# Two-layer transformer with feed-forward blocks, four attention mixers and RMS norms

A Trainium2 kernel in raw Bass, and a series of changes to it. Each change is traced through the code, then its result is given.

Each of two layers runs a gated feed-forward block, four attention mixers of four heads each in the order C, A, B, D, and a second feed-forward block, on 512 tokens of width 1024. SP streams weight blocks into `raw[0]` and `raw[1]`; ScalarE writes each panel's high part, VectorE subtracts to get the low part, and TensorE sums three products per panel in PSUM. In attention the engines work on neighbouring heads: TensorE forms scores, VectorE adds a table and takes row limits, ScalarE exponentiates, TensorE turns the probabilities, and VectorE and ScalarE copy them out before the values are weighed. ScalarE also loads the rotary and bias tables into `tab[0]` and `tab[1]` by DMA. Order between engines comes from counting semaphores whose wait targets in the layer loop are a per-layer stride times `l` plus a position in the layer; `s_full` alone has no stride there and is cleared after the heads of each layer.

## The inputs

The reference program's inputs, by name, type and shape:

~~~text
x: float32 [1, 512, 1024]
norm_ffn1: float32 [2, 1024]
ffn1_gate: float32 [2, 1024, 2816]
ffn1_up: float32 [2, 1024, 2816]
ffn1_down: float32 [2, 2816, 1024]
norm_mix: float32 [2, 1024]
w_in: float32 [2, 1024, 2724]
forget_bias: float32 [2, 4]
mla_q_norm: float32 [2, 256]
mla_kv_norm: float32 [2, 128]
w_uq: float32 [2, 256, 384]
w_ukv: float32 [2, 128, 512]
w_out: float32 [2, 1024, 1024]
norm_ffn2: float32 [2, 1024]
ffn2_gate: float32 [2, 1024, 2816]
ffn2_up: float32 [2, 1024, 2816]
ffn2_down: float32 [2, 2816, 1024]
norm_final: float32 [1024]
~~~

## The kernel

This version passes the check below. Parts that the changes do not touch are left out, as marked.

~~~python
from contextlib import ExitStack
import numpy as np
import concourse.bass as bass
from concourse import mybir
F32 = mybir.dt.float32
F32R = mybir.dt.float32r
ALU = mybir.AluOpType
ACT = mybir.ActivationFunctionType
P = 128
D = 1024
T = 512
DEPTH = 2
KD = D // P
QT = T // P
HD = 64
G = 4
HW = G * HD
FF = 256 * (-(-(8 * D) // (3 * 256)))
KF = FF // P
Q_RANK, KV_RANK, ROPE = D // 4, D // 8, HD // 2
EPS = 1e-6
NEG = -1e30
BIG = 3e38
SCALE = HD ** -0.5
SCALE_MLA = (HD + ROPE) ** -0.5
AQ, AK, AV, BQ, BK, BV = (HW * i for i in range(6))
BF = 6 * HW
CQ = BF + G
CKV = CQ + Q_RANK
CKR = CKV + KV_RANK
DQ = CKR + ROPE
DK, DV = DQ + HW, DQ + 2 * HW
BLK = 256
GU_STEPS = FF // BLK
DN_K = (8, 8, KF - 16)
DN_PAIRS = D // BLK
DN_STEPS = 3 * DN_PAIRS // 2
FFN_STEPS = GU_STEPS + DN_STEPS
MIX_STEPS = 8
LAYER_STEPS = 2 * FFN_STEPS + MIX_STEPS
MIX0, FFN2 = FFN_STEPS, FFN_STEPS + MIX_STEPS
MIX_OUTS = 30
U_FFN1, U_MIX, U_LQ, U_LKV = 0, 1, 2, 3
U_VT = {"C": 4, "A": 6, "B": 10, "D": 14}
U_OT = {"C": 8, "A": 12, "B": 16, "D": 18}
U_FFN2 = 20
LAYER_USES = 21
NORMS = 5
N_FFN1, N_MIX, N_LQ, N_LKV, N_FFN2 = range(NORMS)
LAYER_X = 3 * KD
ORDER = "CABD"
ROWS = {"A": 0, "B": 2, "C": 4, "D": 6}
HEADS = 4 * G
SLOT_PANELS = {
# ... lines 55 to 58 left out
SLOT_VT = {3: "A", 7: "B", 11: "D"}
SLOT_OT = {6: "C", 10: "A", 14: "B", 18: "D"}
DEST = {(1, 0): "qA0", (1, 1): "qA1", (2, 0): "kA0", (2, 1): "kA1", (2, 2): "vA0", (2, 3): "vA1",
        (3, 0): "qB0", (3, 1): "qB1", (3, 2): "kB0", (3, 3): "kB1", (4, 0): "vB0", (4, 1): "vB1",
        (4, 2): "qD0", (4, 3): "qD1", (5, 0): "kD0", (5, 1): "kD1", (5, 2): "vD0", (5, 3): "vD1"}
MIX_COLS = {(1, 0): AQ, (2, 0): AK, (2, 1): AV, (3, 0): BQ, (3, 1): BK, (4, 0): BV, (4, 1): DQ,
            (5, 0): DK, (5, 1): DV}
TRI = [P * i * (i + 1) // 2 for i in range(QT + 1)]
TRT = [sum(T - P * j for j in range(k)) for k in range(QT)]
def mix_out(s, p, o=0):
    base = {0: 0, 1: 4}.get(s, 14 + 4 * (s - 2))
    if s == 1:
        return base + {0: 0, 1: 1, 2: 2, 3: 6}[p] + o
    return base + p
def head_out(n):
    return ORDER[n // G], n % G
def raw_dmas(slot, s):
    return s + 1 + (slot == 1) * (s >= MIX0) + (s >= MIX0 + 1)
def build(nc, a, out):
    ctx = ExitStack()
    with ctx:
        def sb(name, shape, dt=F32):
            return ctx.enter_context(nc.sbuf_tensor(name, shape, dt))
        def sem(name):
            return ctx.enter_context(nc.semaphore(name))
        x = sb("x", [P, KD, T])
        xg_hi = sb("xg_hi", [P, KD, T], F32R)
        xg_lo = sb("xg_lo", [P, KD, T], F32R)
        raw = [sb(f"raw{r}", [P, KD * BLK]) for r in range(2)]
        hi = [sb(f"panel_hi{p}", [P, 8 * P], F32R) for p in range(4)]
        lo = [sb(f"panel_lo{p}", [P, 8 * P], F32R) for p in range(4)]
# ... lines 90 to 92 left out
        sel = sb("sel", [P, G, P], F32R)
        dec = sb("dec", [P, T], F32R)
        tab = [sb(f"tab{j}", [P, T]) for j in range(2)]
        causal = sb("causal", [P, T])
# ... lines 97 to 107 left out
        def at(name, offset, shape, dt=F32):
            return nc.alloc_sbuf_tensor_at(name, shape, dt, offset=start + 4 * offset)
        x_rows = at("x_rows", 0, [P, QT, D])
        y_rows = at("y_rows", 0, [P, QT, D])
# ... lines 112 to 133 left out
        QKV = {"C": (q1, k1, v1), "B": (q1, k1, v1), "A": (q2, k2, v2), "D": (q2, k2, v2)}
        k_misc = at("k_misc", o1 + 14 * T, [P, T])
        k_rot = at("k_rot", o1 + 15 * T, [P, T])
        bank = [ctx.enter_context(nc.psum_tensor(f"bank{b}", [P, T], F32)) for b in range(8)]
        S_BANK, PT_BANK, O_BANK, SMALL = (2, 3), (4, 5), bank[6], bank[7]
# ... lines 139 to 190 left out
        block = ctx.enter_context(nc.Block())
        def rawv(r, k, lo_col, n):
            return raw[r][:, 0:k * BLK].rearrange("p (k c) -> p k c", c=BLK)[:, :, lo_col:lo_col + n]
        def pan(buf, k, n=P):
            return buf[:, 0:k * n].rearrange("p (k c) -> p k c", c=n)
        def pieces(s, p):
            r, half = p // 2, P * (p % 2)
            if MIX0 <= s < FFN2:
# ... lines 199 to 204 left out
                if m == 1 and p >= 2:
# ... lines 206 to 211 left out
                    H = ROPE // 2
# ... lines 213 to 218 left out
            k = KD if d < 0 else DN_K[(2 * d + r) % 3]
            return [((0, P, k), rawv(r, k, half, P))]
        def place(buf, how, k=KD):
            if how[0] == "h":
                _, kq, c0, w, j0, j1 = how
                full = buf[:, 0:kq * 2 * HW].rearrange("p (k c) -> p k c", k=kq)[:, :, c0:c0 + G * w]
                return full.rearrange("p k (h c) -> p k h c", h=G)[:, :, :, j0:j1]
            k = how[2] if len(how) == 3 else k
            return pan(buf, k)[:, :, how[0]:how[1]]
        def each_piece(how, dst, src):
            if how[0] == "h":
                return [(dst(how)[:, k], src[:, k]) for k in range(how[1])]
            return [(dst(how), src)]
        @block.sync
        def _(sp):
# ... lines 234 to 245 left out
            sp.dma_start(ident[:], a["c_ident"]).then_inc(consts_in, 16)
            sp.dma_start(sel_col[:], a["c_sel"]).then_inc(consts_in, 16)
            sp.dma_start(causal[:], a["c_tables"][0]).then_inc(consts_in, 16)
            with nc.allow_non_contiguous_dma(reason="eight numbers"):
                sp.dma_start(fbias[2 * ROPE:2 * ROPE + G, :],
                             a["forget_bias"].rearrange("l g -> g l")).then_inc(consts_in, 16)
            def block_in(l, step, r, src, dst):
                sp.wait_ge(lo_ready, l * (4 * LAYER_STEPS) + step * 4 + 2 * r + 2)
                for d, s in zip(dst, src):
                    sp.dma_start(d, s).then_inc(raw_in[r], 16)
            def cols(w, l, c, n=BLK):
                tiles = w.shape[1] // P
                at_ = slice(c, c + n) if isinstance(c, int) else bass.ds(c, n)
                return w.rearrange("l (k p) n -> p (l k) n", p=P)[:, bass.ds(l * tiles, tiles), at_]
            def ffn_in(l, s0, name):
                with sp.Fori(0, GU_STEPS) as i:
                    for r, w in enumerate(("gate", "up")):
                        block_in(l, s0 + i, r, [cols(a[f"{name}_{w}"], l, i * BLK)], [rawv(r, KD, 0, BLK)])
                for b in range(3 * DN_PAIRS):
                    pair, third = b // 3, b % 3
                    src = cols(a[f"{name}_down"], l, pair * BLK)[:, 8 * third:8 * third + DN_K[third], :]
                    block_in(l, s0 + GU_STEPS + b // 2, b % 2, [src], [rawv(b % 2, DN_K[third], 0, BLK)])
            with sp.Fori(0, DEPTH) as l:
                ffn_in(l, 0, "ffn1")
                block_in(l, MIX0, 0, [cols(a["w_in"], l, CQ)], [rawv(0, KD, 0, BLK)])
                block_in(l, MIX0, 1, [cols(a["w_in"], l, CKV, KV_RANK + ROPE), cols(a["w_in"], l, BF, G)],
                         [rawv(1, KD, 0, KV_RANK + ROPE), rawv(1, KD, KV_RANK + ROPE, G)])
                block_in(l, MIX0 + 1, 0, [cols(a["w_in"], l, AQ)[:, 1:KD], cols(a["w_in"], l, AQ)[:, 0:1]],
                         [rawv(0, KD, 0, BLK)[:, 1:KD], rawv(0, KD, 0, BLK)[:, 0:1]])
                nq, nk = G * (HD + ROPE), G * 2 * HD
                block_in(l, MIX0 + 1, 1,
                         [a["w_uq"][bass.ds(l, 1)].rearrange("o (k p) n -> p (o k) n", p=P),
                          a["w_ukv"][bass.ds(l, 1)].rearrange("o p n -> p (o n)")],
                         [raw[1][:, 0:2 * nq].rearrange("p (k n) -> p k n", k=2),
                          raw[1][:, 2 * nq:2 * nq + nk]])
                for m in range(2, 6):
                    for r in range(2):
                        block_in(l, MIX0 + m, r, [cols(a["w_in"], l, MIX_COLS[m, r])], [rawv(r, KD, 0, BLK)])
                for m in range(6, 8):
                    for r in range(2):
                        block_in(l, MIX0 + m, r, [cols(a["w_out"], l, (2 * (m - 6) + r) * BLK)],
                                 [rawv(r, KD, 0, BLK)])
                ffn_in(l, FFN2, "ffn2")
            for d in range(KD):
# ... lines 290 to 293 left out
        @block.tensor
        def _(pe):
            pe.wait_ge(consts_in, 16 * 13)
            pe.transpose(SMALL[:, 0:62], gain_rows[0:62, :], ident[0:62, 0:62]).then_inc(gain_full, 1)
            pe.wait_ge(x_in, 16)
            for d in range(KD):
                if d >= 2:
                    pe.wait_ge(x_ready, d - 1)
                for q in range(QT):
                    last = pe.transpose(bank[d % 2][:, P * q:P * (q + 1)],
                                        x_rows[:, q, P * d:P * (d + 1)], ident[:])
                last.then_inc(turned, 1)
            pe.wait_ge(setup_done, 9)
            def panel_ready(l, step, p):
                pe.wait_ge(lo_ready, l * (4 * LAYER_STEPS) + step * 4 + p + 5)
            def products(dst, p, k, rhs_hi, rhs_lo, first, last, col=0, n=P, width=P, k0=0):
                w_hi, w_lo = pan(hi[p], k, width), pan(lo[p], k, width)
                for j in range(k):
                    for t, (w, v) in enumerate(((w_hi, rhs_hi), (w_hi, rhs_lo), (w_lo, rhs_hi))):
                        mm = pe.matmul(dst, w[:, j, col:col + n], v[:, k0 + j, :],
                                       start=first and j == 0 and t == 0, stop=last and j == k - 1 and t == 2)
                return mm
            def small_use(l, u):
                pe.wait_ge(small_free, l * LAYER_USES + u)
            def sum_squares(l, u, src):
                small_use(l, u)
                pe.matmul(SMALL[:], ones[:], src, start=True, stop=True).then_inc(small_full, 1)
            def ffn(l, s0, nth, use):
                def gate_up(i, first=False):
                    for p in range(4):
                        panel_ready(l, s0 + i, p)
                        if not first:
                            pe.wait_ge(gated if p < 2 else a_ready,
                                       l * (2 * KF) + (KF if s0 else 0) + i * 2 + p % 2 - 1)
                        products(bank[p][:], p, KD, xg_hi, xg_lo, True, True).then_inc(panel_used, 1)
                        if first and p == 0:
                            pe.wait_ge(sq_summed, (l * 3 + nth + 1) * (KD - 1))
                            sum_squares(l, use, act[0][:])
# ... lines 332 to 336 left out
                for b in range(3 * DN_PAIRS):
                    pair, third = b // 3, b % 3
                    for h in range(2):
                        p = 2 * (b % 2) + h
                        panel_ready(l, s0 + GU_STEPS + b // 2, p)
                        if third == 0 and pair:
                            pe.wait_ge(x_ready, l * LAYER_X + KD * (nth + 1) + 2 * pair + h - 1)
                        products(bank[4 + h][:], p, DN_K[third], a_hi, a_lo, third == 0, third == 2,
                                 k0=8 * third).then_inc(panel_used, 1)
            def project(l, m, p):
                panel_ready(l, MIX0 + m, p)
                j = mix_out(m, p)
                if m >= 6 and (m, p) > (6, 1):
                    pe.wait_ge(x_ready, l * LAYER_X + 2 * KD + 4 * (m - 6) + p - 1)
                elif m < 6 and j >= 2:
                    pe.wait_ge(out_free, l * MIX_OUTS + j - 1)
                n = 2 * ROPE + G if (m, p) == (0, 3) else P
                src = (xg_hi, xg_lo) if m < 6 else (mix_hi, mix_lo)
                products(bank[j % 2][0:n, :], p, KD, *src, True, True, n=n).then_inc(panel_used, 1)
            def up_project(l, p):
                panel_ready(l, MIX0 + 1, p)
                k0, k = (0, Q_RANK // P) if p == 2 else (Q_RANK // P, 1)
                pe.wait_ge(lat_lo_ready, l * 3 + k0 + k)
                for o in range(4):
                    j = mix_out(1, p, o)
                    pe.wait_ge(out_free, l * MIX_OUTS + j - 1)
                    mm = products(bank[j % 2][:], p, k, lat_hi, lat_lo, True, True, col=P * o, width=2 * HW, k0=k0)
                    mm.then_inc(panel_used if o == 3 else up_full, 1)
            def scores(l, n):
                mixer, h = head_out(n)
                q, k, _ = QKV[mixer]
                if mixer == "C":
                    pe.wait_ge(rope_done, l * 8 + 8)
                    pe.wait_ge(out_free, l * MIX_OUTS + mix_out(1, 3, 1) + 1)
                    r0, rows, tile = 0, HD + ROPE, h
                else:
                    keys = next(sp_ for sp_, d in DEST.items() if d == f"k{mixer}{h // 2}")
                    pe.wait_ge(out_free, l * MIX_OUTS + mix_out(*keys) + 1)
                    r0, rows, tile = HD * (h % 2), HD, h // 2
                if n == 2 * G:
                    pe.wait_ge(gate_step, l * 9 + 9)
                for i in range(QT):
                    e = 4 * n + i
                    if e >= 2:
                        pe.wait_ge(logits_ready, l * (4 * HEADS) + e - 1)
                    w = P * (i + 1)
                    dst = bank[S_BANK[i % 2]][:, 0:w]
                    if mixer == "B":
                        pe.matmul(dst, sel[r0:r0 + 36, h, :], dec[r0:r0 + 36, 0:w], start=True, stop=False)
                    pe.matmul(dst, q[r0:r0 + rows, tile, P * i:P * (i + 1)], k[r0:r0 + rows, tile, 0:w],
                              start=mixer != "B", stop=True).then_inc(s_full, 1)
            def turn_probs(l, n):
                for kt in range(QT):
                    if kt == 0:
                        pe.wait_ge(exp_ready, l * (4 * HEADS) + 4 * n + 4)
                    pe.wait_ge(pt_odd if kt % 2 else pt_even, l * (2 * HEADS) + 2 * n + kt // 2)
                    for i in range(kt, QT):
                        last = pe.transpose(bank[PT_BANK[kt % 2]][:, P * i:P * (i + 1)],
                                            prob[n % 2][:, TRI[i] + P * kt:TRI[i] + P * (kt + 1)], ident[:])
                    last.then_inc(pt_full, 1)
            def weigh_values(l, n):
                mixer, h = head_out(n)
                v = QKV[mixer][2]
                pe.wait_ge(pt_even, l * (2 * HEADS) + 2 * n + 2)
                pe.wait_ge(pt_odd, l * (2 * HEADS) + 2 * n + 2)
                if h == 0:
                    pe.wait_ge(small_free, l * LAYER_USES + U_VT[mixer] + 2)
                pe.wait_ge(o_ready, l * HEADS + n)
                for i in range(QT):
                    for kt in range(i + 1):
# ... lines 407 to 410 left out
            def turn_values(l, mixer):
                for pair in range(2):
                    if mixer == "C":
                        done = mix_out(1, 3, 2 + pair)
                    else:
                        done = mix_out(*next(k_ for k_, d in DEST.items() if d == f"v{mixer}{pair}"))
                    pe.wait_ge(out_free, l * MIX_OUTS + done + 1)
                    small_use(l, U_VT[mixer] + pair)
                    for q in range(QT):
                        last = pe.transpose(SMALL[:, P * q:P * (q + 1)], tmp[pair][:, P * q:P * (q + 1)], ident[:])
                    last.then_inc(small_full, 1)
            def turn_outputs(l, mixer):
                pe.wait_ge(o_ready, l * HEADS + G * (ORDER.index(mixer) + 1))
                for pair in range(2):
                    small_use(l, U_OT[mixer] + pair)
                    for q in range(QT):
                        last = pe.transpose(SMALL[:, P * q:P * (q + 1)],
                                            o_rows[:, q, P * pair:P * (pair + 1)], ident[:])
                    last.then_inc(small_full, 1)
# ... lines 430 to 475 left out
        def _(sc):
            def split_hi(l, s, p, step=None):
                step = s if step is None else step
                sc.wait_ge(panel_used, l * (4 * LAYER_STEPS) + step * 4 + p + 1)
                r = p // 2
                sc.wait_ge(raw_in[r], l * (16 * raw_dmas(r, LAYER_STEPS - 1)) + step * 16
                           + 16 * (raw_dmas(r, s) - s))
                for how, src in pieces(s, p):
                    for d, v in each_piece(how, lambda h_: place(hi[p], h_), src):
                        last = sc.activation(d, v, ACT.Copy)
                last.then_inc(hi_ready, 1)
            def x_tile(m, d, g):
                sc.wait_ge(x_ready, m * KD + d + 1)
                sc.activation(xg_hi[:, d, :], x[:, d, :], ACT.Copy, scale=gain[:, g]).then_inc(xg_hi_ready, 1)
                if d >= 3:
                    sc.wait_ge(sq_summed, m * (KD - 1) + d - 2)
                sc.activation((tmp[d % 2] if d else act[0])[:], x[:, d, :], ACT.Square).then_inc(sq_ready, 1)
            def norm_guess(l, n):
                c = l * NORMS + n
                use = (U_FFN1, U_MIX, U_LQ, U_LKV, U_FFN2)[n]
                sc.wait_ge(small_free, l * LAYER_USES + use + 1)
                sc.activation(tmp[1][:], tmp[0][:], ACT.Ln).then_inc(ln_done, 1)
                sc.wait_ge(ln_done, c + 1)
                sc.activation(tmp[1][:], tmp[1][:], ACT.Exp, scale=-0.5).then_inc(guess, 1)
            def ffn(l, s0, nth, nrm, after):
                def gate_up(i, following, step, first=False):
                    for p in range(4):
# ... lines 503 to 509 left out
                        else:
                            sc.wait_ge(a_ready, f)
                            sc.activation(a_hi[:, bass.ds(i * 2 + p - 2, 1), :],
                                          act[p - 2][:].unsqueeze(1), ACT.Copy).then_inc(a_hi_ready, 1)
                gate_up(0, s0, s0 + 1, first=True)
# ... lines 515 to 525 left out
            def gain_at(l, g, d):
                return bass.ds(l * (3 * KD) + g * KD + d, 1)
            def copy_pt(l, n, kt):
                sc.wait_ge(pt_full, l * (4 * HEADS) + 4 * n + kt + 1)
                if n >= 2:
                    sc.wait_ge(o_full, l * HEADS + n - 1)
                w = T - P * kt
                sc.activation(probT[n % 2][:, TRT[kt]:TRT[kt] + w], bank[PT_BANK[kt % 2]][:, P * kt:T],
                              ACT.Copy).then_inc(pt_odd, 1)
            def table_in(which, j):
                sc.dma_start(tab[j][:], a["c_tables"][which]).then_inc(tab_in[j], 16)
            def latent(l, j):
                sc.wait_ge(out_free, l * MIX_OUTS + j + 1)
                sc.activation(lat_sq[:, j, :], lat[:, j, :], ACT.Square).then_inc(lat_sq_ready, 1)
                g = l * 2 + 56 + j if j < 2 else l + 60
                sc.activation(lat_hi[:, j, :], lat[:, j, :], ACT.Copy,
                              scale=gain[:, bass.ds(g, 1)]).then_inc(lat_hi_ready, 1)
            sc.wait_ge(setup_done, 9)
            for d in range(KD):
                x_tile(0, d, slice(d, d + 1))
            with sc.Fori(0, DEPTH) as l:
                for p in range(4):
                    split_hi(l, 0, p)
                ffn(l, 0, 0, N_FFN1, True)
                table_in(1, 0)
                table_in(2, 1)
                for p in range(4):
                    split_hi(l, MIX0 + 1, p)
                    if p == 0:
                        norm_guess(l, N_MIX)
                    if p < 3:
                        latent(l, p)
                split_hi(l, MIX0 + 2, 0)
                norm_guess(l, N_LQ)
                split_hi(l, MIX0 + 2, 1)
                norm_guess(l, N_LKV)
                split_hi(l, MIX0 + 2, 2)
                split_hi(l, MIX0 + 2, 3)
                for n in range(HEADS + 3):
                    if n < HEADS:
                        for i in range(QT):
                            sc.wait_ge(logits_ready, l * (4 * HEADS) + 4 * n + i + 1)
                            pr = prob[n % 2][:, TRI[i]:TRI[i + 1]]
                            sc.activation(pr, pr, ACT.Exp, scale=-1.0, bias=neg_max[:, n % 2, i:i + 1],
                                          accum_out=row_sum[:, n % 4, i:i + 1]).then_inc(exp_ready, 1)
                        if ORDER[min(n + 2, HEADS - 1) // G] in "AD" and n + 2 < HEADS:
                            mixer, h = head_out(n + 2)
                            table_in((3 if mixer == "A" else 7) + h, n % 2)
                    if n == 1:
                        sc.wait_ge(gate_step, l * 9 + 2)
                        g_ = gate[0:G, :]
                        sc.activation(g_, g_, ACT.Exp).then_inc(gate_exp, 1)
                        sc.wait_ge(gate_exp, l * 2 + 1)
                        sc.activation(g_, g_, ACT.Ln, bias=ones[0:G, 0:1]).then_inc(gate_exp, 1)
                    if n in SLOT_OT:
                        mixer = SLOT_OT[n]
                        for pair in range(2):
                            sc.wait_ge(small_full, l * LAYER_USES + U_OT[mixer] + pair + 1)
                            sc.activation(mix_hi[:, ROWS[mixer] + pair, :], SMALL[:], ACT.Copy
                                          ).then_inc(mix_hi_ready, 1)
                    for m, p in SLOT_PANELS.get(n, []):
                        split_hi(l, MIX0 + m + 1, p)
                    if 1 <= n <= HEADS:
                        copy_pt(l, n - 1, 1)
                        copy_pt(l, n - 1, 3)
                for m in (6, 7):
                    for p in range(4):
                        split_hi(l, MIX0 + m + 1, p)
                        d = 4 * (m - 6) + p
                        x_tile(l * 3 + 2, d, gain_at(l, 2, d))
# ... lines 596 to 602 left out
        def _(po):
            def add_squares(m):
                for d in range(1, KD):
                    po.wait_ge(sq_ready, m * KD + d + 1)
                    if d > 1:
                        po.wait_ge(sq_summed, m * (KD - 1) + d - 1)
                    po.tensor_tensor(act[0][:], act[0][:], tmp[d % 2][:], ALU.add).then_inc(sq_summed, 1)
            def ffn(l, second, nth, nrm):
                with po.Fori(0, GU_STEPS) as i:
                    for j in range(2):
                        po.wait_ge(rs_ready, l * NORMS + nrm + 1)
                        po.wait_ge(silu_ready, l * (2 * KF) + (KF if second else 0) + i * 2 + j + 1)
                        po.tensor_tensor(tmp[j][:], tmp[j][:], rs[:], ALU.mult).then_inc(silu_scaled, 1)
                add_squares(l * 3 + nth + 1)
            add_squares(0)
            with po.Fori(0, DEPTH) as l:
# ... lines 619 to 621 left out
                for j in range(2):
                    po.wait_ge(out_free, l * MIX_OUTS + mix_out(1, 2, 2 + j) + 1)
                    po.wait_ge(tab_in[j], l * 80 + 16)
                    po.tensor_tensor(rot[:, j, :], rot[:, j, :], tab[j][:], ALU.mult).then_inc(rope_mul, 1)
                add_squares(l * 3 + 2)
                ffn(l, True, 2, N_FFN2)
        @block.vector
        def _(dv):
            def split_lo(l, s, p, step=None):
                step = s if step is None else step
                dv.wait_ge(hi_ready, l * (4 * LAYER_STEPS) + step * 4 + p + 1)
                for how, src in pieces(s, p):
                    for (d, v), (h_, _) in zip(each_piece(how, lambda q: place(lo[p], q), src),
                                               each_piece(how, lambda q: place(hi[p], q), src)):
                        last = dv.tensor_tensor(d, v, h_.bitcast(F32), ALU.subtract)
                last.then_inc(lo_ready, 1)
            def x_lo(nth, d, g):
                dv.wait_ge(xg_hi_ready, nth + 1)
                dv.scalar_tensor_tensor(xg_lo[:, d, :], x[:, d, :], gain[:, g], xg_hi[:, d, :].bitcast(F32),
                                        ALU.mult, ALU.subtract).then_inc(xg_lo_ready, 1)
            def x_tile(l, src, nth, d, g, half):
                dv.scalar_tensor_tensor(x[:, d, :], src[:], half, x[:, d, :], ALU.mult, ALU.add
                                        ).then_inc(x_ready, 1)
                x_lo(nth, d, g)
            def gain_at(l, g, d):
                return bass.ds(l * (3 * KD) + g * KD + d, 1)
            def norm(l, n, width, dst):
                c = l * NORMS + n
                use = (U_FFN1, U_MIX, U_LQ, U_LKV, U_FFN2)[n]
                dv.wait_ge(small_full, l * LAYER_USES + use + 1)
                dv.tensor_scalar(tmp[0][:], SMALL[:], 1.0 / width, EPS, ALU.mult, ALU.add).then_inc(small_free, 1)
                dv.wait_ge(guess, c + 1)
                dv.tensor_tensor(act[1][:], tmp[1][:], tmp[1][:], ALU.mult).then_inc(newton, 1)
                dv.wait_ge(newton, c * 2 + 1)
                dv.scalar_tensor_tensor(act[1][:], act[1][:], -0.5, tmp[0][:], ALU.mult, ALU.mult).then_inc(newton, 1)
                dv.wait_ge(newton, c * 2 + 2)
                dv.scalar_tensor_tensor(dst, act[1][:], 1.5, tmp[1][:], ALU.add, ALU.mult).then_inc(rs_ready, 1)
                dv.wait_ge(rs_ready, c + 1)
            def panel_done(l, step, p):
                dv.wait_ge(panel_used, l * (4 * LAYER_STEPS) + step * 4 + p + 5)
            def ffn(l, s0, nth, nrm, after):
                def gate_up(i, following, step, first=False):
                    for p in range(4):
# ... lines 665 to 674 left out
                        if p >= 2:
                            dv.wait_ge(a_hi_ready, f)
                            dv.tensor_tensor(a_lo[:, bass.ds(i * 2 + j, 1), :], act[j][:].unsqueeze(1),
                                             a_hi[:, bass.ds(i * 2 + j, 1), :].bitcast(F32),
                                             ALU.subtract).then_inc(a_lo_ready, 1)
                gate_up(0, s0, s0 + 1, first=True)
                with dv.Fori(1, GU_STEPS - 1) as i:
# ... lines 682 to 693 left out
            def emptied(l, o, dst, src, by):
                dv.tensor_tensor(dst, src, by, ALU.mult).then_inc(out_free, 1)
            def values_turned(l, mixer):
                for pair in range(2):
                    dv.wait_ge(small_full, l * LAYER_USES + U_VT[mixer] + pair + 1)
                    dv.tensor_copy(QKV[mixer][2][:, :, P * pair:P * (pair + 1)],
                                   SMALL[:].rearrange("p (q c) -> p q c", q=QT)).then_inc(small_free, 1)
            def latents_and_rotary_key(l):
                for p in range(4):
# ... lines 703 to 713 left out
                    else:
# ... lines 715 to 718 left out
                        for j in range(2):
                            dv.wait_ge(tab_in[j], l * 80 + 16)
                        dv.tensor_tensor(k_rot[0:ROPE, :], k_misc[0:ROPE, :], tab[0][0:ROPE, :], ALU.mult
                                         ).then_inc(rope_in, 1)
# ... lines 723 to 725 left out
                        for h in range(G):
                            dv.tensor_tensor(k1[HD:HD + ROPE, h, :], k_rot[0:ROPE, :], gate[0:ROPE, :], ALU.add
                                             ).then_inc(rope_done, 1)
            def up_projections(l):
                for p in (2, 3):
                    by, dst = lat_rs[:, p - 2, :], (q1, k1)[p - 2]
                    for o in range(4):
# ... lines 733 to 735 left out
                        else:
                            panel_done(l, MIX0 + 1, p)
                        if o < 2:
                            dv.tensor_tensor(dst[0:HD, 2 * o, :], bank[j % 2][0:HD, :], by[0:HD, :], ALU.mult)
# ... lines 740 to 742 left out
                        else:
                            emptied(l, j, tmp[o - 2][:], bank[j % 2][:], by)
                    split_lo(l, MIX0 + 2, p)
                dv.wait_ge(rope_mul, l * 2 + 2)
                for h in range(G):
                    r = slice(ROPE * h, ROPE * (h + 1))
                    dv.tensor_tensor(q1[HD:HD + ROPE, h, :], rot[r, 0, :], rot[r, 1, :], ALU.add).then_inc(rope_done, 1)
            def project(l, m, p):
                panel_done(l, MIX0 + m, p)
                name = DEST[m, p]
                pair, (q, k, _) = int(name[2]), QKV[name[1]]
                dst = {"q": q, "k": k}[name[0]][:, pair, :] if name[0] != "v" else tmp[pair][:]
                emptied(l, mix_out(m, p), dst, bank[mix_out(m, p) % 2][:], rs[:])
                split_lo(l, MIX0 + m + 1, p)
            def gates_in(l):
                dv.tensor_scalar(k_rot[0:G, :], k_misc[2 * ROPE:2 * ROPE + G, :],
                                 fbias[2 * ROPE:2 * ROPE + G, bass.ds(l, 1)], None, ALU.add).then_inc(gate_step, 1)
                dv.wait_ge(gate_step, l * 9 + 1)
                dv.scalar_tensor_tensor(gate[0:G, :], k_rot[0:G, :], -1.0, k_rot[0:G, :], ALU.mult, ALU.min
                                        ).then_inc(gate_step, 1)
            def gates_out(l):
                dv.wait_ge(gate_exp, l * 2 + 2)
                dv.scalar_tensor_tensor(k_rot[0:G, :], k_rot[0:G, :], 0.0, gate[0:G, :], ALU.min, ALU.subtract
                                        ).then_inc(gate_step, 1)
                dv.wait_ge(gate_step, l * 9 + 3)
                dv.tensor_tensor_scan(gate[0:G, :], ones[0:G, 0:1].to_broadcast([G, T]), k_rot[0:G, :], 0.0,
                                      ALU.mult, ALU.add).then_inc(gate_step, 1)
                dv.wait_ge(gate_step, l * 9 + 4)
                dv.tensor_scalar(k_rot[0:G, :], gate[0:G, :], -1.0 / SCALE, None, ALU.mult).then_inc(gate_step, 1)
                dv.wait_ge(gate_step, l * 9 + 5)
                dv.tensor_copy(dec[0:G, :], k_rot[0:G, :]).then_inc(gate_step, 1)
                dv.tensor_copy(dec[64:64 + G, :], k_rot[0:G, :]).then_inc(gate_step, 1)
                dv.wait_ge(gate_step, l * 9 + 6)
                for r in (32, 96):
                    dv.tensor_tensor(dec[r:r + G, :], k_rot[0:G, :], dec[0:G, :].bitcast(F32), ALU.subtract
                                     ).then_inc(gate_step, 1)
            def logits(l, n):
                mixer, h = head_out(n)
                table, scale = causal, SCALE_MLA if mixer == "C" else SCALE
                if mixer in "AD":
                    table = tab[n % 2]
                for i in range(QT):
                    dv.wait_ge(s_full, 4 * n + i + 1)
                    w = P * (i + 1)
                    dv.tensor_tensor_reduce(prob[n % 2][:, TRI[i]:TRI[i + 1]], bank[S_BANK[i % 2]][:, 0:w],
                                            table[:, T - w:T], -scale, BIG, ALU.add, ALU.min,
                                            neg_max[:, n % 2, i:i + 1]).then_inc(logits_ready, 1)
            def copy_pt(l, n, kt):
                dv.wait_ge(pt_full, l * (4 * HEADS) + 4 * n + kt + 1)
                if n >= 2:
                    dv.wait_ge(o_full, l * HEADS + n - 1)
                w = T - P * kt
                dv.tensor_copy(probT[n % 2][:, TRT[kt]:TRT[kt] + w], bank[PT_BANK[kt % 2]][:, P * kt:T]
                               ).then_inc(pt_even, 1)
            def outputs(l, n):
                _, h = head_out(n)
                dv.wait_ge(o_full, l * HEADS + n + 1)
                dv.reciprocal(inv_sum[:, n % 2, :], row_sum[:, n % 4, :]).then_inc(inv_ready, 1)
                dv.wait_ge(inv_ready, l * HEADS + n + 1)
                dv.tensor_tensor(o_rows[:, :, HD * h:HD * (h + 1)],
                                 O_BANK[:, 0:QT * HD].rearrange("p (q c) -> p q c", q=QT),
                                 inv_sum[:, n % 2, :].unsqueeze(2).to_broadcast([P, QT, HD]),
                                 ALU.mult).then_inc(o_ready, 1)
            dv.memset(ones[:], 1.0).then_inc(setup_done, 1)
            dv.memset(dec[:].bitcast(F32), 0.0).then_inc(setup_done, 1)
            dv.memset(sel[:].bitcast(F32), 0.0).then_inc(setup_done, 1)
            dv.memset(inv_sum[:], 0.0).then_inc(panel_used, 4)
            dv.memset(neg_max[:], 0.0).then_inc(lo_ready, 4)
            dv.wait_ge(consts_in, 16 * 13)
            dv.wait_ge(setup_done, 3)
            for r in range(0, P, 32):
                dv.tensor_copy(sel[r:r + G, :, :], sel_col[r:r + G, :].unsqueeze(2).to_broadcast([G, G, P])
                               ).then_inc(setup_done, 1)
            dv.memset(row_sum[:], 0.0).then_inc(setup_done, 1)
            dv.wait_ge(gain_full, 1)
            dv.tensor_copy(gain[:], SMALL[:, 0:62]).then_inc(setup_done, 1)
            dv.wait_ge(setup_done, 9)
            for d in range(KD):
                dv.wait_ge(turned, d + 1)
                dv.tensor_copy(x[:, d, :], bank[d % 2][:]).then_inc(x_ready, 1)
                x_lo(d, d, slice(d, d + 1))
            with dv.Fori(0, DEPTH) as l:
                for p in range(4):
# ... lines 826 to 833 left out
                for n in range(HEADS + 3):
                    if n < HEADS:
                        logits(l, n)
                    if n == 1:
# ... lines 838 to 840 left out
                    if n in SLOT_OT:
                        mixer = SLOT_OT[n]
                        for pair in range(2):
                            dv.wait_ge(mix_hi_ready, l * KD + 2 * ORDER.index(mixer) + pair + 1)
                            row = ROWS[mixer] + pair
                            dv.tensor_tensor(mix_lo[:, row, :], SMALL[:], mix_hi[:, row, :].bitcast(F32),
                                             ALU.subtract).then_inc(small_free, 1)
                    for m, p in SLOT_PANELS.get(n, []):
                        project(l, m, p)
                    if n in SLOT_VT:
                        values_turned(l, SLOT_VT[n])
                    if 1 <= n <= HEADS:
                        copy_pt(l, n - 1, 0)
                        copy_pt(l, n - 1, 2)
                    if n + 1 < HEADS and ORDER[(n + 1) // G] in "AD":
                        mixer, h = head_out(n + 1)
                        earlier = 1 + h // 2 + (2 if mixer == "D" else 0)
                        dv.wait_ge(tab_in[(n + 1) % 2], l * 80 + 16 * (earlier + 1))
                    if 2 <= n <= HEADS + 1:
                        outputs(l, n - 2)
                dv.sem_clear(s_full)
                for m in (6, 7):
                    for p in range(4):
                        panel_done(l, MIX0 + m, p)
                        d = 4 * (m - 6) + p
                        x_tile(l, bank[d % 2], l * LAYER_X + 2 * KD + d, d, gain_at(l, 2, d), 1.0)
                        split_lo(l, MIX0 + m + 1, p)
                ffn(l, FFN2, 2, N_FFN2, False)
            norm(DEPTH, N_FFN1, D, rs[:])
            for d in range(KD):
# ... lines 871 to 875 left out
def tables():
# ... lines 877 to 884 left out
    out.append(np.tile(np.concatenate([cos, cos]), (G, 1)))
    out.append(np.tile(np.concatenate([-sin, sin]), (G, 1)))
    slopes = [2.0 ** (-8.0 * (i + 1) / (2 * G)) for i in range(2 * G)]
    count = (dist <= 128).astype(int) + (dist % 4 == 0) * (dist <= 512) + (dist % 16 == 0) * (dist <= 2048)
    with np.errstate(divide="ignore"):
        log_count = np.log(count.astype(np.float64))
    for s in slopes[1::2]:
        out.append(np.where(ok, -s * dist / SCALE, NEG))
    for s in slopes[0::2]:
        out.append(np.where(ok & (count > 0), (log_count - s * dist) / SCALE, NEG))
    return np.stack(out).astype(f)
_INS = ["x", "norm_ffn1", "ffn1_gate", "ffn1_up", "ffn1_down", "norm_mix", "w_in", "forget_bias", "mla_q_norm",
        "mla_kv_norm", "w_uq", "w_ukv", "w_out", "norm_ffn2", "ffn2_gate", "ffn2_up", "ffn2_down", "norm_final"]
def kernel(**inputs):
# ... lines 899 to 906 left out
    args = {n: nc.dram_tensor(f"in_{n}", v.shape, F32, kind="ExternalInput").ap() for n, v in host.items()}
    out = nc.dram_tensor("out", (1, T, D), F32, kind="ExternalOutput").ap()
# ... lines 909 to 912 left out
~~~

## The check

Each version is built for the chip and then run in the instruction-level simulator with its race detector on. The run must end, and the outputs must be finite and agree with the reference within bounds. A version can fail by a data race (a PSUM bank conflict among them), a semaphore race, a deadlock, NaN or inf, wrong values, a read of memory that it has not written, or a refusal by the build. The simulator fills memory that was never written with NaN and refuses most reads of bytes that still belong to an earlier tile.

## Change 1, to the kernel above

~~~diff
--- before.py
+++ after.py
@@ -73,7 +73,7 @@
 def head_out(n):
     return ORDER[n // G], n % G
 def raw_dmas(slot, s):
-    return s + 1 + (slot == 1) * (s >= MIX0) + (s >= MIX0 + 1)
+    return s + 1 + (slot == 1) * ((s >= MIX0) + (s >= MIX0 + 1))
 def build(nc, a, out):
     ctx = ExitStack()
     with ctx:
~~~

The extra DMA that `raw_dmas` counts from `MIX0 + 1` onward is now counted for slot 1 only, not for both slots. Two things are to be checked: whether `raw_dmas` for slot 0 equals the number of DMAs that `block_in` issues on `raw_in[0]` at `MIX0 + 1`, and whether the per-layer total in `split_hi` matches the increments `raw_in` receives per layer.

`block_in` gives every DMA of its list `.then_inc(raw_in[r], 16)` and has no wait between two of them. At `MIX0 + 1`, step 18, slot 0's list still holds two copies, `[:, 1:KD]` and `[:, 0:1]`. Steps 0 to 17 issue one DMA each on `raw_in[0]`, which makes 18 × 16 = 288, so these two take the count to 304 and then to 320. `raw_dmas(0, 18)` is now 19, and `split_hi` in layer 0 waits for 18 × 16 + 16 = 304.

The Trainium skill's page "DMA: Bandwidth & Descriptors" says that the engine completions of two DMAs in flight on one semaphore add up together. The count of 304 can therefore come from either copy or from parts of both, and ScalarE may read `raw[0]` while one is still landing. That is a semaphore race.

For the whole layer, `raw_dmas(0, LAYER_STEPS - 1)` is 42, or 672, while `raw_in[0]` receives 43 × 16 = 688. Every later slot 0 wait is also at least 16 short, but step 18 of layer 0 is met first.

Verdict: it fails with a semaphore race.

Result: the version failed with a semaphore race.

~~~text
SemaphoreRace: Activation (I-4777) waits for semaphore $105 raw_in0 >= 304, which can be met by SP (I-260) (incremented it to 304) and also by SP (I-263) (incremented it to 320): on hardware the wait may pass after either.
~~~

## Change 2, to the kernel above

~~~diff
--- before.py
+++ after.py
@@ -73,7 +73,7 @@
 def head_out(n):
     return ORDER[n // G], n % G
 def raw_dmas(slot, s):
-    return s + 1 + (slot == 1) * (s >= MIX0) + (s >= MIX0 + 1)
+    return s + 1 + (slot == 1) * ((s >= MIX0) + (s >= MIX0 + 1))
 def build(nc, a, out):
     ctx = ExitStack()
     with ctx:
@@ -255,8 +255,7 @@
                     sp.dma_start(d, s).then_inc(raw_in[r], 16)
             def cols(w, l, c, n=BLK):
                 tiles = w.shape[1] // P
-                at_ = slice(c, c + n) if isinstance(c, int) else bass.ds(c, n)
-                return w.rearrange("l (k p) n -> p (l k) n", p=P)[:, bass.ds(l * tiles, tiles), at_]
+                return w.rearrange("l (k p) n -> p (l k) n", p=P)[:, bass.ds(l * tiles, tiles), bass.ds(c, n)]
             def ffn_in(l, s0, name):
                 with sp.Fori(0, GU_STEPS) as i:
                     for r, w in enumerate(("gate", "up")):
@@ -270,8 +269,7 @@
                 block_in(l, MIX0, 0, [cols(a["w_in"], l, CQ)], [rawv(0, KD, 0, BLK)])
                 block_in(l, MIX0, 1, [cols(a["w_in"], l, CKV, KV_RANK + ROPE), cols(a["w_in"], l, BF, G)],
                          [rawv(1, KD, 0, KV_RANK + ROPE), rawv(1, KD, KV_RANK + ROPE, G)])
-                block_in(l, MIX0 + 1, 0, [cols(a["w_in"], l, AQ)[:, 1:KD], cols(a["w_in"], l, AQ)[:, 0:1]],
-                         [rawv(0, KD, 0, BLK)[:, 1:KD], rawv(0, KD, 0, BLK)[:, 0:1]])
+                block_in(l, MIX0 + 1, 0, [cols(a["w_in"], l, AQ)], [rawv(0, KD, 0, BLK)])
                 nq, nk = G * (HD + ROPE), G * 2 * HD
                 block_in(l, MIX0 + 1, 1,
                          [a["w_uq"][bass.ds(l, 1)].rearrange("o (k p) n -> p (o k) n", p=P),
@@ -303,7 +301,7 @@
                     last = pe.transpose(bank[d % 2][:, P * q:P * (q + 1)],
                                         x_rows[:, q, P * d:P * (d + 1)], ident[:])
                 last.then_inc(turned, 1)
-            pe.wait_ge(setup_done, 9)
+            pe.wait_ge(setup_done, 7)
             def panel_ready(l, step, p):
                 pe.wait_ge(lo_ready, l * (4 * LAYER_STEPS) + step * 4 + p + 5)
             def products(dst, p, k, rhs_hi, rhs_lo, first, last, col=0, n=P, width=P, k0=0):
@@ -374,7 +372,7 @@
                     pe.wait_ge(out_free, l * MIX_OUTS + mix_out(*keys) + 1)
                     r0, rows, tile = HD * (h % 2), HD, h // 2
                 if n == 2 * G:
-                    pe.wait_ge(gate_step, l * 9 + 9)
+                    pe.wait_ge(gate_step, l * 7 + 7)
                 for i in range(QT):
                     e = 4 * n + i
                     if e >= 2:
@@ -540,7 +538,7 @@
                 g = l * 2 + 56 + j if j < 2 else l + 60
                 sc.activation(lat_hi[:, j, :], lat[:, j, :], ACT.Copy,
                               scale=gain[:, bass.ds(g, 1)]).then_inc(lat_hi_ready, 1)
-            sc.wait_ge(setup_done, 9)
+            sc.wait_ge(setup_done, 7)
             for d in range(KD):
                 x_tile(0, d, slice(d, d + 1))
             with sc.Fori(0, DEPTH) as l:
@@ -572,7 +570,7 @@
                             mixer, h = head_out(n + 2)
                             table_in((3 if mixer == "A" else 7) + h, n % 2)
                     if n == 1:
-                        sc.wait_ge(gate_step, l * 9 + 2)
+                        sc.wait_ge(gate_step, l * 7 + 2)
                         g_ = gate[0:G, :]
                         sc.activation(g_, g_, ACT.Exp).then_inc(gate_exp, 1)
                         sc.wait_ge(gate_exp, l * 2 + 1)
@@ -757,25 +755,23 @@
             def gates_in(l):
                 dv.tensor_scalar(k_rot[0:G, :], k_misc[2 * ROPE:2 * ROPE + G, :],
                                  fbias[2 * ROPE:2 * ROPE + G, bass.ds(l, 1)], None, ALU.add).then_inc(gate_step, 1)
-                dv.wait_ge(gate_step, l * 9 + 1)
+                dv.wait_ge(gate_step, l * 7 + 1)
                 dv.scalar_tensor_tensor(gate[0:G, :], k_rot[0:G, :], -1.0, k_rot[0:G, :], ALU.mult, ALU.min
                                         ).then_inc(gate_step, 1)
             def gates_out(l):
                 dv.wait_ge(gate_exp, l * 2 + 2)
                 dv.scalar_tensor_tensor(k_rot[0:G, :], k_rot[0:G, :], 0.0, gate[0:G, :], ALU.min, ALU.subtract
                                         ).then_inc(gate_step, 1)
-                dv.wait_ge(gate_step, l * 9 + 3)
+                dv.wait_ge(gate_step, l * 7 + 3)
                 dv.tensor_tensor_scan(gate[0:G, :], ones[0:G, 0:1].to_broadcast([G, T]), k_rot[0:G, :], 0.0,
                                       ALU.mult, ALU.add).then_inc(gate_step, 1)
-                dv.wait_ge(gate_step, l * 9 + 4)
+                dv.wait_ge(gate_step, l * 7 + 4)
                 dv.tensor_scalar(k_rot[0:G, :], gate[0:G, :], -1.0 / SCALE, None, ALU.mult).then_inc(gate_step, 1)
-                dv.wait_ge(gate_step, l * 9 + 5)
+                dv.wait_ge(gate_step, l * 7 + 5)
                 dv.tensor_copy(dec[0:G, :], k_rot[0:G, :]).then_inc(gate_step, 1)
-                dv.tensor_copy(dec[64:64 + G, :], k_rot[0:G, :]).then_inc(gate_step, 1)
-                dv.wait_ge(gate_step, l * 9 + 6)
-                for r in (32, 96):
-                    dv.tensor_tensor(dec[r:r + G, :], k_rot[0:G, :], dec[0:G, :].bitcast(F32), ALU.subtract
-                                     ).then_inc(gate_step, 1)
+                dv.wait_ge(gate_step, l * 7 + 6)
+                dv.tensor_tensor(dec[32:32 + G, :], k_rot[0:G, :], dec[0:G, :].bitcast(F32), ALU.subtract
+                                 ).then_inc(gate_step, 1)
             def logits(l, n):
                 mixer, h = head_out(n)
                 table, scale = causal, SCALE_MLA if mixer == "C" else SCALE
~~~

Block `AQ` becomes one DMA with `raw_dmas` to match, `cols` always uses `bass.ds`, two `setup_done` waits drop to 7, and `gates_out` writes only `dec` rows from 0 and 32, `gate_step` counting 7 per layer. Two things are to be checked: whether `gain` is written before ScalarE reads it, and whether every `dec` row that `scores` reads for mixer B holds its decay term.

`setup_done` counts three memsets, four `sel` copies, the `row_sum` memset and, ninth, the copy into `gain`. ScalarE's first reader of `gain` is `x_tile(0, d, slice(d, d + 1))`, which opens with `sc.wait_ge(x_ready, m * KD + d + 1)`. VectorE raises `x_ready` only behind its own `dv.wait_ge(setup_done, 9)`, so `gain` is written by then.

`gates_in` and `gates_out` now raise `gate_step` 2 + 5 = 7 times a layer, and all waits use that stride. The data are another matter. `gates_out` writes `dec[0:G, :]` and `dec[32:32 + G, :]`; rows 64 to 67 and 96 to 99 keep the 0.0 of `dv.memset(dec[:].bitcast(F32), 0.0)`. In `scores`, `r0` is `HD * (h % 2)`, so heads 1 and 3 of mixer B multiply `sel[r0:r0 + 36, h, :]` by `dec` rows 64 to 99, which are all zero.

`logits` uses `causal` for mixer B, so the decay reaches the logits through that matmul alone. Half of mixer B's heads attend without their forget decay in both layers: everything is ordered and finite, but the values are wrong.

Verdict: it gives wrong values.

Result: the version gave wrong values.

~~~text
output 0 (1, 512, 1024): relative error 2.586e-01 (under 2e-2 is asked for); farthest at (0, 420, 700): 0.6664835214614868 for -1.7628653049468994
~~~

## Change 3, to the kernel above

~~~diff
--- before.py
+++ after.py
@@ -73,7 +73,7 @@
 def head_out(n):
     return ORDER[n // G], n % G
 def raw_dmas(slot, s):
-    return s + 1 + (slot == 1) * (s >= MIX0) + (s >= MIX0 + 1)
+    return s + 1 + (slot == 1) * ((s >= MIX0) + (s >= MIX0 + 1))
 def build(nc, a, out):
     ctx = ExitStack()
     with ctx:
@@ -255,8 +255,7 @@
                     sp.dma_start(d, s).then_inc(raw_in[r], 16)
             def cols(w, l, c, n=BLK):
                 tiles = w.shape[1] // P
-                at_ = slice(c, c + n) if isinstance(c, int) else bass.ds(c, n)
-                return w.rearrange("l (k p) n -> p (l k) n", p=P)[:, bass.ds(l * tiles, tiles), at_]
+                return w.rearrange("l (k p) n -> p (l k) n", p=P)[:, bass.ds(l * tiles, tiles), bass.ds(c, n)]
             def ffn_in(l, s0, name):
                 with sp.Fori(0, GU_STEPS) as i:
                     for r, w in enumerate(("gate", "up")):
@@ -270,8 +269,7 @@
                 block_in(l, MIX0, 0, [cols(a["w_in"], l, CQ)], [rawv(0, KD, 0, BLK)])
                 block_in(l, MIX0, 1, [cols(a["w_in"], l, CKV, KV_RANK + ROPE), cols(a["w_in"], l, BF, G)],
                          [rawv(1, KD, 0, KV_RANK + ROPE), rawv(1, KD, KV_RANK + ROPE, G)])
-                block_in(l, MIX0 + 1, 0, [cols(a["w_in"], l, AQ)[:, 1:KD], cols(a["w_in"], l, AQ)[:, 0:1]],
-                         [rawv(0, KD, 0, BLK)[:, 1:KD], rawv(0, KD, 0, BLK)[:, 0:1]])
+                block_in(l, MIX0 + 1, 0, [cols(a["w_in"], l, AQ)], [rawv(0, KD, 0, BLK)])
                 nq, nk = G * (HD + ROPE), G * 2 * HD
                 block_in(l, MIX0 + 1, 1,
                          [a["w_uq"][bass.ds(l, 1)].rearrange("o (k p) n -> p (o k) n", p=P),
@@ -303,7 +301,7 @@
                     last = pe.transpose(bank[d % 2][:, P * q:P * (q + 1)],
                                         x_rows[:, q, P * d:P * (d + 1)], ident[:])
                 last.then_inc(turned, 1)
-            pe.wait_ge(setup_done, 9)
+            pe.wait_ge(setup_done, 7)
             def panel_ready(l, step, p):
                 pe.wait_ge(lo_ready, l * (4 * LAYER_STEPS) + step * 4 + p + 5)
             def products(dst, p, k, rhs_hi, rhs_lo, first, last, col=0, n=P, width=P, k0=0):
@@ -781,6 +779,8 @@
                 table, scale = causal, SCALE_MLA if mixer == "C" else SCALE
                 if mixer in "AD":
                     table = tab[n % 2]
+                    before = 1 + h // 2 + (2 if mixer == "D" else 0)
+                    dv.wait_ge(tab_in[n % 2], l * 80 + 16 * (before + 1))
                 for i in range(QT):
                     dv.wait_ge(s_full, 4 * n + i + 1)
                     w = P * (i + 1)
@@ -852,10 +852,6 @@
                     if 1 <= n <= HEADS:
                         copy_pt(l, n - 1, 0)
                         copy_pt(l, n - 1, 2)
-                    if n + 1 < HEADS and ORDER[(n + 1) // G] in "AD":
-                        mixer, h = head_out(n + 1)
-                        earlier = 1 + h // 2 + (2 if mixer == "D" else 0)
-                        dv.wait_ge(tab_in[(n + 1) % 2], l * 80 + 16 * (earlier + 1))
                     if 2 <= n <= HEADS + 1:
                         outputs(l, n - 2)
                 dv.sem_clear(s_full)
~~~

Block `AQ` becomes one DMA with `raw_dmas` to match, `cols` always uses `bass.ds`, TensorE waits for `setup_done` at 7, and the `tab_in` wait moves into `logits`. Two things are to be checked: whether TensorE's work after that wait stays ordered behind the remaining setup writes, and whether each `tab[n % 2]` is loaded before `logits` reads it and not refilled earlier.

Past the seventh `setup_done` count, VectorE still has the `row_sum` memset and the `gain` copy, which reads `SMALL[:, 0:62]`. The four `sel` copies are counts four to seven, so TensorE's `sel` operand is covered. TensorE's `sum_squares` overwrites `SMALL[:]`, but behind `panel_ready(0, 0, 0)`, which wants `lo_ready` at 5. The `neg_max` memset supplies 4; the fifth is a `split_lo` in VectorE's layer loop, behind `dv.wait_ge(setup_done, 9)`. The `gain` copy is over by then.

Slot 0 now issues one DMA per step, 42 × 16 = 672, as `raw_dmas` counts.

Each `tab_in[j]` receives one rotary, two A and two D loads per layer, which is 80. `logits` asks for 32, 32, 48, 48 on the heads of A and 64, 64, 80, 80 on those of D, each the count of that head's load. ScalarE's pass `n` calls `table_in` after waiting for `logits_ready` at `4 * n + 4`, so `logits(l, n)` has read `tab[n % 2]`. The rotary tables are read before `rope_done` reaches `l * 8 + 8`, for which C's scores wait.

Verdict: it passes the check.

Result: the version passed the check.

## Change 4, to the kernel above

~~~diff
--- before.py
+++ after.py
@@ -73,7 +73,7 @@
 def head_out(n):
     return ORDER[n // G], n % G
 def raw_dmas(slot, s):
-    return s + 1 + (slot == 1) * (s >= MIX0) + (s >= MIX0 + 1)
+    return s + 1 + (slot == 1) * ((s >= MIX0) + (s >= MIX0 + 1))
 def build(nc, a, out):
     ctx = ExitStack()
     with ctx:
@@ -270,8 +270,7 @@
                 block_in(l, MIX0, 0, [cols(a["w_in"], l, CQ)], [rawv(0, KD, 0, BLK)])
                 block_in(l, MIX0, 1, [cols(a["w_in"], l, CKV, KV_RANK + ROPE), cols(a["w_in"], l, BF, G)],
                          [rawv(1, KD, 0, KV_RANK + ROPE), rawv(1, KD, KV_RANK + ROPE, G)])
-                block_in(l, MIX0 + 1, 0, [cols(a["w_in"], l, AQ)[:, 1:KD], cols(a["w_in"], l, AQ)[:, 0:1]],
-                         [rawv(0, KD, 0, BLK)[:, 1:KD], rawv(0, KD, 0, BLK)[:, 0:1]])
+                block_in(l, MIX0 + 1, 0, [cols(a["w_in"], l, AQ)], [rawv(0, KD, 0, BLK)])
                 nq, nk = G * (HD + ROPE), G * 2 * HD
                 block_in(l, MIX0 + 1, 1,
                          [a["w_uq"][bass.ds(l, 1)].rearrange("o (k p) n -> p (o k) n", p=P),
@@ -781,6 +780,8 @@
                 table, scale = causal, SCALE_MLA if mixer == "C" else SCALE
                 if mixer in "AD":
                     table = tab[n % 2]
+                    before = 1 + h // 2 + (2 if mixer == "D" else 0)
+                    dv.wait_ge(tab_in[n % 2], l * 80 + 16 * (before + 1))
                 for i in range(QT):
                     dv.wait_ge(s_full, 4 * n + i + 1)
                     w = P * (i + 1)
~~~

Block `AQ` is loaded by one DMA instead of two, `raw_dmas` drops that extra DMA for slot 0, and `logits` gains its own `tab_in` wait for mixers A and D. Two things are to be checked: whether `raw_dmas` matches the DMAs issued on each `raw_in` at every step, and whether the added `tab_in` target is reached by loads ScalarE issues without needing that `logits` call.

`split_hi` waits for 16 × `raw_dmas(r, s)` plus the layer's base. Slot 0 now gets one DMA at each of 42 steps, and `raw_dmas(0, s)` is `s + 1`: 304 at step 18, 672 for the layer. Slot 1 gets two DMAs at step 17 and two at step 18. `raw_dmas(1, 17)` is 19, which is 17 + 2, `raw_dmas(1, 18)` is 21, and the layer total is 44. Each target is the sum of all DMAs of that slot up to and including the awaited block.

The added wait uses `before`, the same formula as `earlier` in VectorE's pass `n - 1`: 32 or 48 for A, 64 or 80 for D, on the same `tab_in[n % 2]`. That older wait remains and stands first in program order, so the new one finds its count reached. The load it counts is issued in ScalarE's pass `n - 2`, behind the Exps of head `n - 2`, which need no logits of VectorE later than `logits(l, n - 2)`. `logits(l, n)` is not needed for it, so no circle arises.

Verdict: it passes the check.

Result: the version passed the check.

## Change 5, on top of change 4

~~~diff
--- before.py
+++ after.py
@@ -853,10 +853,6 @@
                     if 1 <= n <= HEADS:
                         copy_pt(l, n - 1, 0)
                         copy_pt(l, n - 1, 2)
-                    if n + 1 < HEADS and ORDER[(n + 1) // G] in "AD":
-                        mixer, h = head_out(n + 1)
-                        earlier = 1 + h // 2 + (2 if mixer == "D" else 0)
-                        dv.wait_ge(tab_in[(n + 1) % 2], l * 80 + 16 * (earlier + 1))
                     if 2 <= n <= HEADS + 1:
                         outputs(l, n - 2)
                 dv.sem_clear(s_full)
~~~

The `tab_in` wait that VectorE made one head ahead, before `outputs`, is removed, leaving the one inside `logits`. Two things are to be checked: whether the wait in `logits` covers every head of A and D with the count of the load that fills its `tab[n % 2]`, and whether `table_in` refills a `tab` buffer only after its previous table has been read.

ScalarE loads the table of head `n` in its pass `n - 2`, into the buffer of the same parity. Before that, each buffer takes one rotary table per layer, at 16. Heads 4 and 5 then bring `tab_in[0]` and `tab_in[1]` to 32, heads 6 and 7 to 48, heads 12 and 13 to 64, heads 14 and 15 to 80. In `logits`, `16 * (before + 1)` gives exactly these, and the wait stands ahead of the `dv.tensor_tensor_reduce` that reads `table`. The removed wait stood between `copy_pt` and `outputs`; `outputs` reads `row_sum`, `O_BANK` and `inv_sum`, none of them a table.

For a refill, take `tab[0]`: head 6's table is issued in pass 4, behind `sc.wait_ge(logits_ready, ...)` up to `4 * 4 + 4`. VectorE raises that count with the last read of head 4's table. The same wait precedes every `table_in` of the loop, so one load per buffer is outstanding and none overwrites a table in use; before the loads of heads 4 and 5 it waits for logits of C, whose scores wait for `rope_done` and so for the reads of the rotary tables. The kernel stays ordered, with values unchanged.

Verdict: it passes the check.

Result: the version passed the check.

## Change 6, to the kernel above

~~~diff
--- before.py
+++ after.py
@@ -540,7 +540,7 @@
                 g = l * 2 + 56 + j if j < 2 else l + 60
                 sc.activation(lat_hi[:, j, :], lat[:, j, :], ACT.Copy,
                               scale=gain[:, bass.ds(g, 1)]).then_inc(lat_hi_ready, 1)
-            sc.wait_ge(setup_done, 9)
+            sc.wait_ge(setup_done, 7)
             for d in range(KD):
                 x_tile(0, d, slice(d, d + 1))
             with sc.Fori(0, DEPTH) as l:
@@ -572,7 +572,7 @@
                             mixer, h = head_out(n + 2)
                             table_in((3 if mixer == "A" else 7) + h, n % 2)
                     if n == 1:
-                        sc.wait_ge(gate_step, l * 9 + 2)
+                        sc.wait_ge(gate_step, l * 7 + 2)
                         g_ = gate[0:G, :]
                         sc.activation(g_, g_, ACT.Exp).then_inc(gate_exp, 1)
                         sc.wait_ge(gate_exp, l * 2 + 1)
~~~

ScalarE now waits for `setup_done` at 7 instead of 9, and its `gate_step` wait uses a stride of 7 per layer instead of 9. Two things are to be checked: whether `gain` is written before ScalarE's first `x_tile` reads it, and whether `l * 7 + 2` is reached, in each layer, only after that layer's `gates_in` has written `gate`.

ScalarE's first use of `gain` is the scale operand in `x_tile`, behind `sc.wait_ge(x_ready, m * KD + d + 1)`. VectorE makes its first `x_ready` increment after its own `dv.wait_ge(setup_done, 9)`, and the ninth increment is the copy into `gain`. Lowering ScalarE's own wait to 7 loses nothing.

VectorE's counting of `gate_step` is untouched: two in `gates_in`, then one for each of seven instructions in `gates_out`, nine per layer. In layer 0 ScalarE's target is 2, the second increment of `gates_in`, which is right. In layer 1 the target is 1 × 7 + 2 = 9, and layer 0 already left the semaphore at 9. That layer's `gates_in` raises it to 10 and, with the write of `gate[0:G, :]`, to 11.

So the wait holds nothing in layer 1. ScalarE's Exp reads and rewrites `gate[0:G, :]` without waiting for increment 11, and `gates_in` waits only for VectorE's own `l * 9 + 1`; the `logits_ready` count that ScalarE met covers VectorE only up to `logits(l, 1)`, ahead of its `if n == 1:` block. The two writes of `gate` are unordered, which is a data race.

Verdict: it fails with a data race.

Result: the version failed with a data race.

~~~text
RaceCondition: Single-core race (core 0)
WRITE(gate) without proper synchronization with prior op WRITE(gate) which is Activation instruction #640, but this WRITE is only synchronized with Activation instructions through #635.
Prior Instruction I-4934 : ACT Activation wait:S[gate_step]>=R[Activation_tmp_4931] out=[dt.float32@gate_set:[[512, 4], [1, 512]]] in=[dt.float32@gate_set:[[512, 4], [1, 512]], 0, 1, 0] func=ActivationFunctionType.Exp  update:S[gate_exp]++1
[cut]
~~~

## Change 7, to the kernel above

~~~diff
--- before.py
+++ after.py
@@ -781,6 +781,10 @@
                 table, scale = causal, SCALE_MLA if mixer == "C" else SCALE
                 if mixer in "AD":
                     table = tab[n % 2]
+                    before = 1 + h // 2 + (2 if mixer == "D" else 0)
+                    dv.wait_ge(tab_in[n % 2], l * 80 + 16 * (before + 1))
+                if n >= 2:
+                    dv.wait_ge(pt_full, l * (4 * HEADS) + 4 * (n - 1))
                 for i in range(QT):
                     dv.wait_ge(s_full, 4 * n + i + 1)
                     w = P * (i + 1)
~~~

`logits` gains a `tab_in` wait for mixers A and D and, from the third head on, a wait for `pt_full` at `4 * (n - 1)` within the layer. Two things are to be checked: whether TensorE can finish `turn_probs` for head `n - 2` without anything VectorE does from `logits(l, n)` onward, and whether the `tab_in` target is reached by loads issued before that head's `logits`.

`turn_probs` raises `pt_full` four times per head. In pass `n - 1` VectorE ran its two `copy_pt` calls for head `n - 2`, which waited for up to `4 * (n - 2) + 3`. The new target, `4 * (n - 1)`, lacks only the turn `kt` = 3 of that head. This turn waits for `pt_odd` at `2 * (n - 2) + 1`, which is ScalarE's copy of `kt` = 1.

That copy needs `pt_full` at `4 * (n - 2) + 2` and, from the third head on, an `o_full` count; VectorE's own copies of the head waited for the same `o_full` and a higher `pt_full`. Ahead of it in that pass ScalarE does the Exps of head `n - 1`, in pass 1 the gate's Exp and Ln, the `mix_hi` writes and the panels of `SLOT_PANELS`. VectorE's pass `n - 1` has supplied those logits and waited for the matching `mix_hi_ready` and `hi_ready`; the gate's Exp waits for `gates_in`, which VectorE runs by the end of its pass 1. So the last turn finishes without `logits(l, n)`.

The `tab_in` target equals `16 * (earlier + 1)`, awaited already in pass `n - 1`. ScalarE issued that load in pass `n - 2`, behind the Exps of head `n - 2`, so the count is there.

Verdict: it passes the check.

Result: the version passed the check.
